# A change to a kernel

A Trainium2 kernel in raw Bass. Each change is traced through the code before it is run; then its result is given, and at the end why.

## The inputs

From the reference program:

~~~python
D_MODEL = 2048
BATCH = 1
SEQ = 512
DEPTH = 1
SB_HEADS = 16
SB_HEAD_DIM = 64
SB_WIDTH = SB_HEADS * SB_HEAD_DIM
SB_BLOCK = 128
RWKV_HEADS = 16
RWKV_HEAD_DIM = 64
RWKV_WIDTH = RWKV_HEADS * RWKV_HEAD_DIM
DECAY_LORA = 64
ICLR_LORA = 64
GATE_LORA = 160
N_SHIFT_MIX = 6
GN_EPS = 64e-5
IN_COLS = 3 * SB_WIDTH + 4 * RWKV_WIDTH + 2 * D_MODEL
IN_SPLITS = (SB_WIDTH, 2 * SB_WIDTH, 3 * SB_WIDTH,
             3 * SB_WIDTH + RWKV_WIDTH, 3 * SB_WIDTH + 2 * RWKV_WIDTH,
             3 * SB_WIDTH + 3 * RWKV_WIDTH, 3 * SB_WIDTH + 4 * RWKV_WIDTH,
             3 * SB_WIDTH + 4 * RWKV_WIDTH + D_MODEL)
PEER_HEADS = 8
PEER_TOPK = 16
N_KEYS = 128
N_EXPERTS = N_KEYS * N_KEYS
PEER_KEY_DIM = 256
PEER_CHUNK = 128
PLE_DIM = 256
LN_EPS = 1e-5
DEEPNORM_ALPHA = (2 * DEPTH) ** 0.25
DEEPNORM_BETA = (8 * DEPTH) ** -0.25
kernel_name = 'hybrid_stickbreak_rwkv7_peer_block'
~~~

The reference program's inputs, by name, type and shape:

~~~text
x: float32 [1, 512, 2048]
p: float32 [1, 1, 512, 256]
w_in: float32 [1, 2048, 11264]
rwkv_mu: float32 [1, 6, 1024]
rwkv_w0: float32 [1, 1024]
rwkv_w_lora1: float32 [1, 1024, 64]
rwkv_w_lora2: float32 [1, 64, 1024]
rwkv_a0: float32 [1, 1024]
rwkv_a_lora1: float32 [1, 1024, 64]
rwkv_a_lora2: float32 [1, 64, 1024]
rwkv_g_lora1: float32 [1, 1024, 160]
rwkv_g_lora2: float32 [1, 160, 1024]
rwkv_k_k: float32 [1, 1024]
rwkv_k_a: float32 [1, 1024]
rwkv_r_k: float32 [1, 16, 64]
rwkv_lnx_w: float32 [1, 1024]
rwkv_lnx_b: float32 [1, 1024]
w_up_a: float32 [1, 1024, 2048]
w_up_b: float32 [1, 1024, 2048]
w_o: float32 [1, 2048, 2048]
ln1_w: float32 [1, 2048]
ln1_b: float32 [1, 2048]
peer_w_q: float32 [1, 2048, 2048]
peer_sub_keys: float32 [1, 2, 128, 128]
peer_u: float32 [1, 16384, 2048]
peer_v: float32 [1, 16384, 2048]
ple_w_gate: float32 [1, 2048, 2048]
ple_w_proj: float32 [1, 256, 2048]
ln2_w: float32 [1, 2048]
ln2_b: float32 [1, 2048]
~~~

## The kernel

This version passes the check below. Parts that the changes do not touch are left out, as marked.

~~~python
import itertools
import math
from contextlib import ExitStack
import concourse.bass as bass
from concourse import mybir
P = 128
T = 512
D = 2048
KT = D // P
NB = T // P
IN_COLS = 11264
F32 = mybir.dt.float32
# ... lines 13 to 17 left out
def semaphores(nc, ctx, prefix):
    made = []
    def sem(name):
        made.append(nc.alloc_semaphore(prefix + name))
        return made[-1]
    def give_back():
        nc.clear_and_free_semaphores(made)
        nc.all_engine_barrier()
    ctx.callback(give_back)
    return sem
class Steps:
    def __init__(self, eng_sem, first, names):
        self.sem, self.first, self.names = eng_sem, first, names.split()
# ... lines 31 to 46 left out
        self.pool, self.sem, self.n = pool, sem, 0
# ... lines 48 to 53 left out
    def keep(self, tile, op, pattern, channel, fill, base=0):
# ... lines 55 to 87 left out
    Q = 4
# ... lines 89 to 92 left out
        sem = semaphores(nc, ctx, "a_")
        def sb(name, shape, dt=F32):
            return ctx.enter_context(nc.sbuf_tensor("a_" + name, shape, dt))
        ident = sb("ident", [P, P])
        xin = sb("xin", [P, NB, D])
        u_raw = [xin[:, r, :].rearrange("p (g f) -> p g f", g=4) for r in range(2)]
# ... lines 99 to 102 left out
        ps = ctx.enter_context(nc.psum_tensor("a_ps", [P, 8, T], F32))
# ... lines 104 to 109 left out
        stored = [sem(f"stored{u}") for u in range(2)]
        u_in, u_stored = [sem(f"u_in{r}") for r in range(2)], [sem(f"u_stored{r}") for r in range(2)]
        u_turned = sem("u_turned")
        block = ctx.enter_context(nc.Block())
# ... lines 114 to 122 left out
        def _(pool):
            Setup(pool, ident_done).identity(ident)
# ... lines 125 to 169 left out
        def _(pe):
            pe.wait_ge(ident_done, 2)
            for n in range(NB):
                pe.wait_ge(x_in[n], 16)
            for k in range(KT):
                if k >= 8:
                    pe.wait_ge(xt_lo, k - 7)
                for n in range(NB):
                    t = pe.transpose(ps[:, k % 8, n * P:(n + 1) * P], xin[:, n, k * P:(k + 1) * P], ident[:, :])
                t.then_inc(x_turned, 1)
            pe.wait_ge(xt_lo, KT)
            def step(q, i, s, more):
                pe.wait_ge(lo_done, q + 1)
                pe.wait_ge(out_done[s % 2], i * 2 + (s // 2 + 1))
                for k in range(KT):
                    mm = product(pe, ps[:, s, :], [w[h][s][:, k, :] for h in range(2)],
                                 [xt[h][:, k, :] for h in range(2)], k == 0, k == KT - 1)
                mm.then_inc(blocks_done, 1)
            looped(pe, lambda: pe.sem_inc(blocks_done, 4), step)
# ... lines 189 to 227 left out
        def _(act):
            halves(act, "hi", nc.scalar.copy, hi_done)
        @block.vector
        def _(dve):
            halves(dve, "lo", nc.vector.tensor_copy, lo_done)
class Late:
    KQ, Q = 4, KT // 4
    def __init__(self, sb, sem, w_in, proj_t, xt, banks, first, blocks, loads, halves):
        self.xt, self.banks, self.first, self.blocks = xt, banks, first, blocks
        self.pieces, self.RR, self.WR = blocks * self.Q, loads, halves
# ... lines 238 to 241 left out
        self.hi, self.lo, self.used, self.kept, self.stored = (
            sem(n) for n in ("piece_hi", "piece_lo", "piece_used", "late_kept", "late_stored"))
# ... lines 244 to 253 left out
    def finish(self, queue):
        queue.wait_ge(self.stored, 16 * self.blocks)
# ... lines 256 to 295 left out
PARAMS = ["rwkv_w0", "rwkv_a0", "rwkv_k_k", "rwkv_k_a", "rwkv_r_k", "rwkv_lnx_w", "rwkv_lnx_b"]
DECAY = -math.exp(-0.5)
def rwkv_prepare(nc, proj_t, rwkv_mu, vecs, w_lora1, w_lora2, a_lora1, a_lora2, g_lora1, g_lora2,
# ... lines 299 to 302 left out
    with ExitStack() as ctx:
        def sb(name, shape, dt=F32):
            return ctx.enter_context(nc.sbuf_tensor("b_" + name, shape, dt))
        sem = semaphores(nc, ctx, "b_")
        ident = sb("ident", [P, P])
# ... lines 308 to 310 left out
        rows = sb("rows", [(6 + len(PARAMS)) * MB, P])
# ... lines 312 to 338 left out
        ps = ctx.enter_context(nc.psum_tensor("b_ps", [P, 8, T], F32))
# ... lines 340 to 346 left out
        AFTER = {"lora": 4, "gate": 2, "square": 2, "bonus": 2, "turned": 1}
# ... lines 348 to 353 left out
        block = ctx.enter_context(nc.Block())
# ... lines 355 to 659 left out
        self.a_in, self.row, self.stored = sem("a_in"), sem("row"), sem("wt_stored")
# ... lines 661 to 665 left out
    def finish(self, sp):
        sp.wait_ge(self.stored, 16)
# ... lines 668 to 683 left out
def rwkv_scan(nc, xg_d, gb_d, vk_d, decay_d, wt_d, y_d, proj_t, w_in, xt, xg_first, vk_first, at_d, at_raw, at_in):
    R = 4
    with ExitStack() as ctx:
        def sb(name, shape, dt=F32):
            return ctx.enter_context(nc.sbuf_tensor("s_" + name, shape, dt))
        sem = semaphores(nc, ctx, "s_")
# ... lines 690 to 695 left out
        ident = sb("ident", [P, P])
        dec = sb("dec", [P, MB, NC])
        ps = ctx.enter_context(nc.psum_tensor("s_ps", [P, 8, T], F32))
# ... lines 699 to 703 left out
        AHEAD = 3
        Y = ps[:, 6, :].rearrange("p (m j) -> p m j", j=HD)
        x_in, rest_in = ([sem(f"{n}{u}") for u in range(R)] for n in ("x_in", "rest_in"))
        const, dec_in, kept = sem("const"), sem("dec_in"), sem("kept")
# ... lines 708 to 713 left out
        block = ctx.enter_context(nc.Block())
# ... lines 715 to 721 left out
        def _(pool):
            for i in range(late.RR):
                late.load(pool, i)
            Setup(pool, const).identity(ident)
            for i in range(late.RR, late.pieces):
                late.load(pool, i)
                if i % late.Q == 0 and i >= 2 * late.Q:
                    late.store(pool, i // late.Q - 2)
            late.store(pool, IN_SCAN - 2)
            late.store(pool, IN_SCAN - 1)
            late.finish(pool)
# ... lines 733 to 790 left out
                        pe.wait_ge(ac_.sem, ac_.at(c, "x1"))
# ... lines 792 to 812 left out
        def _(act):
            for i in range(AHEAD):
                late.upper(act, i)
            for c in range(NC):
                t = Turn(act, ac_, c)
                act.wait_ge(pe_.sem, pe_.at(c, "x1"))
                t.mark("x1", act.copy(xs[:, part(1), :], X[:, 1, :, :]))
                act.wait_ge(pe_.sem, pe_.at(c, "u1"))
                t.mark("u1", act.copy(us[:, part(1), :], U[:, 1, :, :]))
                for i in range(2 * c + AHEAD, min(2 * c + AHEAD + 2, late.pieces)):
                    late.upper(act, i)
                act.wait_ge(pe_.sem, pe_.at(c, "y"))
                if c >= 2:
                    act.wait_ge(y_out[c % 2], 32 * (c // 2))
                t.mark("y", act.copy(ys[c % 2][:, :, :], Y[:, :, :]))
# ... lines 828 to 856 left out
def attention_and_inverse(nc, proj_t, at_d, gx_d, wt_d, w_in, xt, expert_u, raw_d, qkv_first, xg_first, vk_first,
# ... lines 858 to 864 left out
    AFTER = {"scores": 3, "sums0": 1, "sums1": 1, "values": 1}
    PER_PAIR = sum(AFTER.values())
    assert PER_PAIR * NPAIR == PIECES
    with ExitStack() as ctx:
        def sb(name, shape, dt=F32):
            return ctx.enter_context(nc.sbuf_tensor("d_" + name, shape, dt))
        sem = semaphores(nc, ctx, "d_")
        made = sb("made", [P, 4, P])
        const = sb("const", [P, 4, P], F32R)
        ident = made[:, 0, :]
# ... lines 875 to 883 left out
        ps = ctx.enter_context(nc.psum_tensor("d_ps", [P, 8, T], F32))
        late = Late(sb, sem, w_in, proj_t, xt, [ps[:, 6 + n, :] for n in range(2)], IN_COLS // P - LATE, BLOCKS, 2, 3)
        RR, WR, Q = late.RR, late.WR, late.Q
# ... lines 887 to 896 left out
        block = ctx.enter_context(nc.Block())
# ... lines 898 to 956 left out
        def _(pool):
            inverse.load(pool)
            c = Setup(pool, filled)
            c.identity(ident)
            c.fill(made[:, 1:3, :], -1.0)
            c.keep(made[:, 2, :], ALU.is_ge, [[-1, P]], 1, 0.0)
            c.fill(made[:, 3, :], 0.0)
            c.keep(made[:, 3, :], ALU.is_gt, [[1, P]], -1, MASKED)
            assert c.n == 6
            for i in range(PIECES):
                late.lower(pool, i)
# ... lines 968 to 1032 left out
            def scale(p):
                qkv_here(act, p)
                act.activation(qs[p % 2][:, :], qkv[p % 2][:, 0, :], ACT.Copy, scale=HD ** -0.5).then_inc(scaled, 1)
# ... lines 1036 to 1113 left out
            def add(p, e):
                dve.wait_ge(ln_done[e], p + 1)
                dve.tensor_tensor(re[e][:, :], re[e][:, :], na[e][:, :], ALU.add).then_inc(sp_done[e], 1)
# ... lines 1117 to 1134 left out
LN_EPS = 1e-5
ALPHA = 2 ** 0.25
GATE_A, GATE_B = 7 * MB, 7 * MB + KT
def finish_and_mix(nc, y_d, cols_d, bonus_d, gate_d, proj_t, at_d, yb2, w_up_a, w_up_b, w_o, ctx_mixed, ctx_next, ga):
    GB, GW, G = 2, 256, D // 256
    AHEAD, SLOTS, OPEN_B, BANKS, TURN_AT = 5, 8, 3, 6, 6
# ... lines 1141 to 1156 left out
    with ExitStack() as ctx:
        def sb(name, shape, dt=F32):
            return ctx.enter_context(nc.sbuf_tensor("m_" + name, shape, dt))
        sem = semaphores(nc, ctx, "m_")
        ident = sb("ident", [P, P])
        col = sb("col", [P, 13, MB])
        mean = sb("mean", [P, NB, H])
        var = sb("var", [P, NB, H])
        w = [[sb(f"w{p}{r}", [P, MB, P], F32R) for r in range(3)] for p in range(2)]
        gb = sb("gb", [P, OPEN_B, T])
        ps = ctx.enter_context(nc.psum_tensor("m_ps", [P, 8, T], F32))
        const, col_in, bonus_in, gate_in = sem("const"), sem("col_in"), sem("bonus_in"), sem("gate_in")
        y_in = [sem(f"y_in{n}") for n in range(NB)]
        centre_ = Steps(sem("centred"), 0, "sum mean centre")
        spread_ = Steps(sem("spread"), 0, "sumsq var")
        norm_ = Steps(sem("normed"), 0, "inv norm")
        squared, rooted = sem("squared"), sem("rooted")
        turned, scaled, out, yb_hi, yb_lo = sem("turned"), sem("scaled"), sem("out"), sem("yb_hi"), sem("yb_lo")
# ... lines 1175 to 1180 left out
        made, ga_open, gb_open, ga_gated, gb_gated, summed, mixed_hi, mixed_lo = (
            sem(n) for n in ("made", "ga_open", "gb_open", "ga_gated", "gb_gated", "summed", "mixed_hi", "mixed_lo"))
        block = ctx.enter_context(nc.Block())
# ... lines 1184 to 1281 left out
        def _(pool):
            Setup(pool, const).identity(ident)
            for v in range(MERGED, len(units)):
                if units[v][0] == 0:
                    lo_part(pool, v)
# ... lines 1287 to 1296 left out
        def _(act):
# ... lines 1298 to 1306 left out
                act.wait_ge(centre_.sem, centre_.at(n, "centre"))
                act.activation(sq[:, n, :], y[:, n, :], ACT.Square).then_inc(squared, 1)
            def root(n):
                act.wait_ge(spread_.sem, spread_.at(n, "var"))
# ... lines 1311 to 1330 left out
            for m in range(MB):
                act.wait_ge(turned, m + 1)
                act.activation(yb[:, m, :], ps[:, BANKS + m % 2, :], ACT.Identity, bias=col[:, 12, m:m + 1],
                               scale=col[:, 11, m:m + 1]).then_inc(scaled, 1)
# ... lines 1335 to 1365 left out
        def _(dve):
# ... lines 1367 to 1370 left out
            def centre(n):
                c = Turn(dve, centre_, n)
                dve.wait_ge(y_in[n], 16)
                c.then("sum", dve.tensor_reduce(mean[:, n, :], heads(y, n), AX, ALU.add))
                c.then("mean", dve.tensor_scalar(mean[:, n, :], mean[:, n, :], 1.0 / HD, None, ALU.mult))
                c.mark("centre", dve.tensor_tensor(heads(y, n), heads(y, n), each(mean, n), ALU.subtract))
            def spread(n):
# ... lines 1378 to 1380 left out
                c.mark("var", dve.tensor_scalar(var[:, n, :], var[:, n, :], 1.0 / HD, GN_EPS, ALU.mult, ALU.add))
# ... lines 1382 to 1460 left out
class Norm:
    def __init__(self, nc, ctx, prefix, sem, early=False):
# ... lines 1463 to 1466 left out
        self.measured = Steps(sem("measured"), 0, "stats moments eps")
        self.inverted = Steps(sem("inverted"), 0, "inv less")
        self.steps = Steps(sem("norm"), 0, "gain shift")
        self.root, self.centred = sem("root"), sem("centred")
# ... lines 1471 to 1485 left out
        c.mark("less", dve.scalar_tensor_tensor(mv[:, 2:3], mv[:, 0:1], -1.0, mv[:, 1:2], ALU.mult, ALU.mult))
    def scale(self, dve, n, x, gain, shift):
        c = Turn(dve, self.steps, n)
        dve.wait_ge(self.centred, n + 1)
        c.then("gain", dve.tensor_tensor(x, x, gain, ALU.mult))
        c.mark("shift", dve.tensor_tensor(x, x, shift, ALU.add))
# ... lines 1492 to 1499 left out
    def centre(self, act, n, x):
        mv = self.mv[n % self.rings]
        act.wait_ge(self.inverted.sem, self.inverted.at(n, "less"))
        act.activation(x, x, ACT.Identity, bias=mv[:, 2:3], scale=mv[:, 1:2]).then_inc(self.centred, 1)
# ... lines 1504 to 1512 left out
def out_project(nc, mixed, w, raw, w_o, x, ln_w, ln_b, x1_d, expert_u, turned_d, query_raw, query_in, w_q):
# ... lines 1514 to 1516 left out
    with ExitStack() as ctx:
        def sb(name, shape, dt=F32):
            return ctx.enter_context(nc.sbuf_tensor("o_" + name, shape, dt))
        sem = semaphores(nc, ctx, "o_")
        ident = sb("ident", [P, P])
        res = sb("res", [P, NB, D])
        gain, shift = sb("gain", [P, D]), sb("shift", [P, D])
        u_raw = [query_raw, sb("u_raw1", [P, 4, D // 4])]
        u_turn = sb("u_turn", [P, KT, P])
        norm = Norm(nc, ctx, "o", sem, early=True)
        ps = ctx.enter_context(nc.psum_tensor("o_ps", [P, 8, T], F32))
        const, x_in, ln_in, w_hi, w_lo = sem("const"), sem("x_in"), sem("ln_in"), sem("w_hi"), sem("w_lo")
        raw_in = [sem(f"raw_in{u}") for u in range(3)]
        made, added, turned, stored = sem("made"), sem("added"), sem("turned"), sem("stored")
        x2_hi, x2_lo = sem("x2_hi"), sem("x2_lo")
        u_in, u_turned, u_stored = [sem(f"u_in{r}") for r in range(2)], sem("u_turned"), sem("u_stored")
        block = ctx.enter_context(nc.Block())
# ... lines 1534 to 1539 left out
        def _(pool):
            Setup(pool, const).identity(ident)
# ... lines 1542 to 1571 left out
                sp.wait_ge(norm.steps.sem, norm.steps.at(n, "shift"))
# ... lines 1573 to 1594 left out
                pe.wait_ge(norm.steps.sem, norm.steps.at(n, "shift"))
# ... lines 1596 to 1614 left out
        def _(act):
            act.sem_inc(w_hi, 2)
            for q in range(2, PIECES):
                part_of(act, "hi", q)
            def keep(n):
                for k in range(0, KT, 4):
                    act.wait_ge(turned, (n * KT + k) // 4 + 1)
                    split(nc.scalar, nc.vector, "hi", *turned_of(n, k), x2_hi)
            for n in range(NB):
                norm.take_root(act, n)
                if n >= 1:
                    norm.centre(act, n - 1, res[:, n - 1, :])
            norm.centre(act, NB - 1, res[:, NB - 1, :])
            for n in range(NB):
                keep(n)
        @block.vector
        def _(dve):
# ... lines 1632 to 1639 left out
            def add(g):
                for n in range(NB):
                    add_block(g, n)
                dve.wait_ge(added, NB * (g + 1))
                for n in range(NB):
                    norm.stats_of(dve, n, g, res[:, n, :])
# ... lines 1646 to 1661 left out
            def scale(n):
                if n == 0:
                    dve.wait_ge(ln_in, 32)
                norm.scale(dve, n, res[:, n, :], gain[:, :], shift[:, :])
# ... lines 1666 to 1677 left out
PH = 8
TOPK = 16
NKEY = 128
LEAST = -3.0e38
SEL = PH * TOPK
PD = 256
FOLD = 4
FEW = P // FOLD
FETCH = P + FEW
DENSE = T - FETCH
JOBS = SEL + SEL // FOLD
KEPT = 3
def route(nc, x2, w_q, sub_keys, p_in, w_gate, w_proj, x1_d, found, gates, fetch_idx, fetch_gates, base_d, xs_d,
# ... lines 1691 to 1696 left out
    with ExitStack() as ctx:
        def sb(name, shape, dt=F32):
            return ctx.enter_context(nc.sbuf_tensor("f_" + name, shape, dt))
        sem = semaphores(nc, ctx, "f_")
        ident = sb("ident", [P, P])
# ... lines 1702 to 1719 left out
        total = sb("total", [P, NB, PH])
# ... lines 1721 to 1724 left out
        ps = ctx.enter_context(nc.psum_tensor("f_ps", [P, 8, T], F32))
        const, keys_in, keys_turned, keys_kept = sem("const"), sem("keys_in"), sem("keys_turned"), sem("keys_kept")
# ... lines 1727 to 1744 left out
        block = ctx.enter_context(nc.Block())
# ... lines 1746 to 1784 left out
        def _(pool):
# ... lines 1786 to 1792 left out
            def base(g):
# ... lines 1794 to 1805 left out
        def _(sp):
# ... lines 1807 to 1844 left out
            for f in range(FOLD):
                rows, cols = slice(f * FEW, (f + 1) * FEW), slice(f * SEL // FOLD, (f + 1) * SEL // FOLD)
# ... lines 1847 to 1855 left out
        def _(pe):
# ... lines 1857 to 1892 left out
            for r in range(NR):
                g, kq = divmod(r, PIECE)
                pe.wait_ge(g_lo, r + 1)
                for n in range(NB):
                    rows = slice(n * P, (n + 1) * P)
# ... lines 1898 to 1962 left out
                    act.wait_ge(sm.sem, sm.at(0, "less"))
# ... lines 1964 to 2007 left out
                c.mark("shift", dve.tensor_scalar(half[:, 0, :, :], pos[:, :, :], 4, None, ALU.logical_shift_right))
# ... lines 2009 to 2036 left out
            c.then("first", dve.tensor_copy(sums, b3[:, :, 0]))
            c.mark("less", dve.tensor_tensor(b3, b3, sums.unsqueeze(2).broadcast_to(over), ALU.subtract))
# ... lines 2039 to 2057 left out
def gate_matrix(nc, found, gates, gate_d, grid_last, last_stored, xs_d, xs):
    QUAD = 4
# ... lines 2060 to 2062 left out
    RING = 4
    with ExitStack() as ctx:
        def sb(name, shape, dt=F32):
            return ctx.enter_context(nc.sbuf_tensor("g_" + name, shape, dt))
        sem = semaphores(nc, ctx, "g_")
        ident = sb("ident", [P, P])
# ... lines 2069 to 2072 left out
        right = [sb(f"right{r}", [P, QUAD, NKEY]) for r in range(RING)]
# ... lines 2074 to 2076 left out
        ps = ctx.enter_context(nc.psum_tensor("g_ps", [P, 8, T], F32))
        const, named, turned, kept = sem("const"), sem("named"), sem("turned"), sem("kept")
# ... lines 2079 to 2081 left out
        block = ctx.enter_context(nc.Block())
# ... lines 2083 to 2085 left out
        def _(pool):
            c = Setup(pool, const)
            c.identity(ident)
            c.step(pool.iota(iota[:, :], pattern=[[1, NKEY]], base=0, channel_multiplier=0))
            assert c.n == 3
        @block.sync
        def _(sp):
            gv = gate_d.rearrange("b n t -> n b t")
            for h in range(2):
                sp.dma_start(xs[h][:, :, :].bitcast(F32), xs_d[h]).then_inc(xs_in, 16)
            for n in range(NB - 2):
                sp.wait_ge(grid_kept, NQ * (n + 1) - SKIP)
                first = FETCH - P if n == 0 else 0
                t = P * (n + 1) - FETCH
                sp.dma_start(gv[:, :, t + first:t + P], grid[n % 2][:, :, first:P]).then_inc(grid_stored[n], 16)
            sp.wait_ge(xs_in, 32)
            for stored in grid_stored:
                sp.wait_ge(stored, 16)
        @block.tensor
        def _(pe):
            pe.wait_ge(const, 2)
            for n in range(NB - 1):
                for i, z in enumerate((found[0], found[1], gates)):
                    t = pe.transpose(ps[:, n, i * P:(i + 1) * P], z[:, n + 1, :], ident[:, :])
                t.then_inc(turned, 1)
            for u in range(UNITS):
                pe.wait_ge(ones_made, u + 1)
                if by_act(u):
                    pe.wait_ge(right_made, u // 3 + 1)
                if u >= RING:
                    pe.wait_ge(grid_kept, u - RING + 1)
                for i in range(QUAD):
                    mm = pe.matmul(ps[:, 4 + u % RING, i * P:(i + 1) * P], left[u % RING][:, i, :],
                                   right[u % RING][:, i, :], start=True, stop=True)
                mm.then_inc(made, 1)
        @block.scalar
        def _(act):
            for n in range(NB - 1):
                act.wait_ge(turned, n + 1)
                act.copy(by_choice[n][:, :, :].rearrange("p c t -> p (c t)"), ps[:, n, 0:3 * P])
                act.activation(minus[n][:, :], ps[:, n, 0:P], ACT.Copy, scale=-1.0).then_inc(kept, 1)
# ... lines 2127 to 2154 left out
        def _(dve):
            dve.wait_ge(const, 3)
            dve.tensor_copy(iota_f[:, :], iota[:, :]).then_inc(named, 1)
            dve.wait_ge(named, 1)
            for u in range(UNITS):
# ... lines 2160 to 2167 left out
                if not by_act(u):
                    wide = [P, QUAD, NKEY]
                    ins = dve.tensor_tensor(
                        right[u % RING][:, :, :], iota_f[:, :].unsqueeze(1).broadcast_to(wide),
# ... lines 2172 to 2178 stand in the diff
    CH, ADDED = KT, KT - KEPT
    HB = 2
    YB = 8 - HB - KEPT
    AR, RR, UR, VR, WR = 7, 4, 3, 2, 3
    SLOTS = (1, 2, 3, 5, 6, 7, 9, 10, 11, 13)
    EARLY_STEPS, LATE_USES, SPLIT = 4, 22, DENSE - P
    with ExitStack() as ctx:
        def sb(name, shape, dt=F32, side="left"):
            return ctx.enter_context(nc.sbuf_tensor("h_" + name, shape, dt, side=side))
        sem = semaphores(nc, ctx, "h_")
        u_raw = [sb(f"u_raw{r}", [P, D // 2]) for r in range(UR)]
        u_turn = [sb(f"u_turn{r}", [P, Q, P]) for r in range(2)]
        ut = [[sb(f"ut{p}{r}", [P, Q, P], F32R) for r in range(WR)] for p in range(2)]
        v_raw = [sb(f"v_raw{r}", [P, GRP, Q * P]) for r in range(VR)]
# ... lines 2193 to 2200 stand in the diff
        u_in = [sem(f"u_in{r}") for r in range(UR)]
        v_in = [sem(f"v_in{r}") for r in range(VR)]
        gt_in = [sem(f"gt_in{r}") for r in range(2)]
        row_in = [sem(f"row_in{r}") for r in range(RR)]
        u_turned, u_hi, u_lo, h_used = sem("u_turned"), sem("u_hi"), sem("u_lo"), sem("h_used")
# ... lines 2206 to 2211 stand in the diff
        last = STEPS + GRP
        def block_of(s):
# ... lines 2214 to 2216 left out
        raw_before = [sum(is_raw(z) for z in range(s)) for s in range(STEPS + 1)]
        in_before = [16 * (h // UR + 1) for h in range(2 * STEPS)]
        def job(j):
            few = j % 5 == 4
            return int(few), j // 5 if few else j // 5 * 4 + j % 5
        def use(r):
# ... lines 2223 to 2229 stand in the diff
        def bank_of(y):
            g, c = divmod(y, CH)
            n = g * ADDED + min(c, ADDED)
            return (HB + n % YB if c < ADDED else HB + YB + c - ADDED), n
        def u_quarter(s, q):
# ... lines 2235 to 2237 left out
            return u_raw[h % UR][:, q % 2 * Q * P:(q % 2 + 1) * Q * P].rearrange("p (c e) -> p c e", e=P)
        @block.sync
        def _(sp):
            def load_u(h):
# ... lines 2242 to 2245 left out
                if is_raw(s):
                    sp.dma_start(u_raw[h % UR][:, :], raw_d[b - TURNED, h % 2]).then_inc(u_in[h % UR], 16)
# ... lines 2248 to 2266 left out
            for s in range(last):
# ... lines 2268 to 2274 left out
                if early:
                    sp.wait_ge(a_gated, EARLY_STEPS)
                    sp.dma_start(x1[0][:, :], x1_d[0:P, :]).then_inc(x1_in, 16)
                    for f in range(FOLD):
                        sp.dma_start(x1[1][f * FEW:(f + 1) * FEW, :], x1_d[P:FETCH, :]).then_inc(x1_in, 16)
                t = s - GRP + VR
                if VR <= t < STEPS:
                    sp.wait_ge(v_lo, Q * (t - VR) + Q)
# ... lines 2283 to 2288 stand in the diff
                for q in range(Q):
                    if s < STEPS:
                        n = Q * s + q
                        pe.wait_ge(u_lo, n + 1)
                        if q == 0 and s >= HB:
                            pe.wait_ge(gelu_done, s - HB + 1)
                        for k in range(Q):
                            d = Q * q + k
                            mm = product(pe, ps[:, s % HB, 0:DENSE], [ut[h][n % WR][:, k, :] for h in range(2)],
                                         [z[:, d, :] for z in xs], d == 0, d == KT - 1)
                        mm.then_inc(h_used, 1)
                    if s >= GRP:
# ... lines 2301 to 2304 left out
                        if c < ADDED and n >= YB:
                            pe.wait_ge(y_added, n - YB + 1)
                        for b in range(GRP):
                            e = s // GRP * GRP - GRP + b
                            if s % GRP == 0 and q == 0:
                                pe.wait_ge(a_lo, e + 1)
# ... lines 2311 to 2313 left out
                        mm.then_inc(y_made, 1)
        @block.scalar
        def _(act):
# ... lines 2317 to 2325 left out
            def v_half(s, q):
                y = Q * s + q
                act.wait_ge(v_in[s % VR], 16 * (s // VR + 1))
                if y >= WR:
                    act.wait_ge(y_made, y - WR + 1)
                split(nc.scalar, nc.vector, "hi", v_raw[s % VR][:, :, q * P:(q + 1) * P], v[0][y % WR][:, :, :], None,
                      v_hi)
            def hidden(s):
                act.wait_ge(h_used, Q * s + Q)
                if s >= 1:
                    act.wait_ge(a_lo, s)
                act.activation(hid[:, :], ps[:, s % HB, 0:DENSE], ACT.Gelu).then_inc(gelu_done, 1)
            def hidden_half(s):
                act.wait_ge(a_gated, s + 1)
                if s >= AR:
                    act.wait_ge(y_made, Q * GRP * ((s - AR) // GRP + 1))
                split(nc.scalar, nc.vector, "hi", hid[:, :], a[0][s % AR][:, :], None, a_hi)
            def choice(j):
                few, c = job(j)
                act.wait_ge(row_used, max(2 * j, 1))
                act.activation(acts[:, j:j + 1], acts[:, j:j + 1], ACT.Gelu).then_inc(dot_gelu, 1)
# ... lines 2347 to 2357 stand in the diff
                    r = uses_at(n - 1)
                    if r is not None and use(r)[0]:
                        choice(use(r)[1])
                    t, z = divmod(n + WR, Q)
                    if t < STEPS:
                        u_half(t, z)
# ... lines 2364 to 2369 stand in the diff
                if not is_raw(s):
                    return
# ... lines 2372 to 2375 left out
                turn(dve, u_turn[q % 2][:, :, :], u_raw[h % UR][:, :].rearrange("p (g f) -> p g f", g=4), q % 2)\
# ... lines 2377 to 2398 left out
            def add(y):
                bank, n = bank_of(y)
                c = y % CH
                if c >= ADDED:
                    return
                dve.wait_ge(y_made, y + 1)
                out, made = yt[:, c, :], ps[:, bank, 0:DENSE]
                if y < CH:
                    dve.tensor_copy(out, made).then_inc(y_added, 1)
                else:
                    dve.tensor_tensor(out, out, made, ALU.add).then_inc(y_added, 1)
            def use_row(r):
                of_u, j = use(r)
                few = job(j)[0]
                dve.wait_ge(row_in[r % RR], 16 * (r // RR + 1))
                if r == 0:
                    dve.wait_ge(x1_in, 16 + 16 * FOLD)
                    dve.wait_ge(cleared, len(y_fetch))
                if of_u:
                    dve.tensor_tensor_reduce(rows[r % RR][:, :], rows[r % RR][:, :], x1[few][:, :], 1.0, 0.0, ALU.mult,
                                             ALU.add, acts[:, j:j + 1]).then_inc(row_used, 1)
                else:
                    y = y_fetch[few]
                    dve.wait_ge(dot_act, j + 1)
# ... lines 2423 to 2428 stand in the diff
                u_rest(0, q)
            for s in range(last):
                for q in range(Q):
                    n = Q * s + q
                    if q == 0 and 1 <= s <= STEPS:
                        gate_hidden(s - 1)
                    t, z = divmod(n + WR + 1, Q)
                    if t < STEPS:
# ... lines 2437 to 2439 left out
                    if n >= Q * GRP + 1:
                        add(n - Q * GRP - 1)
                    t, z = divmod(n + WR, Q)
                    if t < STEPS:
                        u_rest(t, z)
                    t, z = divmod(n - Q * GRP + WR, Q)
                    if 0 <= t < STEPS:
                        v_rest(t, z)
# ... lines 2448 to 2457 stand in the diff
            dve.wait_ge(row_used, 2 * JOBS)
        @block.gpsimd
        def _(pool):
            pool.wait_ge(last_stored, 16)
            pool.wait_ge(a_gated, EARLY_STEPS)
            for y in y_fetch:
                pool.memset(y[:, :], 0.0).then_inc(cleared, 1)
            for r in range(2 * JOBS):
                if r >= RR:
                    pool.wait_ge(row_used, r - RR + 1)
                of_u, j = use(r)
                few, c = job(j)
# ... lines 2470 to 2589 stand in the diff
    proj_t = dram("proj_t", [IN_COLS, T])
# ... lines 2591 to 2595 left out
    x1_d, base_d = dram("x1_d", [T, D]), dram("base_d", [T, D])
    xs_d, sums_d = dram("xs_d", [2, P, KT, DENSE]), dram("sums_d", [NKEY, NKEY, DENSE])
# ... lines 2598 to 2605 left out
    sem = semaphores(nc, ctx_run, "x_")
# ... lines 2607 to 2620 left out
    with ExitStack() as ctx:
        widths = (("first", SEL), ("few", SEL // FOLD))
        fetch_idx = [ctx.enter_context(nc.sbuf_tensor(f"idx_{n}", [P, c], U32)) for n, c in widths]
        fetch_gates = [ctx.enter_context(nc.sbuf_tensor(f"gates_{n}", [P, c], F32)) for n, c in widths]
        with ExitStack() as ctx_choice:
            found = [ctx_choice.enter_context(nc.sbuf_tensor(f"found{i}", [P, NB, SEL], F32)) for i in range(2)]
            gates = ctx_choice.enter_context(nc.sbuf_tensor("gates", [P, NB, SEL], F32))
            with ExitStack() as ctx_mixed:
                ctx_next = ExitStack()
                with ExitStack() as ctx_yb:
                    yb2 = [ctx_yb.enter_context(nc.sbuf_tensor(f"yb_{p}", [P, MB, T], F32R, side="right"))
                           for p in ("hi", "lo")]
# ... lines 2633 to 2635 left out
                query_raw = ctx_mixed.enter_context(nc.sbuf_tensor("query_raw", [P, 4, D // 4], F32, side="right"))
                query_in = semaphores(nc, ctx_mixed, "q_")("query_in")
# ... lines 2638 to 2640 left out
                route(nc, mixed, a["peer_w_q"], a["peer_sub_keys"], a["p"], a["ple_w_gate"], a["ple_w_proj"], x1_d,
                      found, gates, fetch_idx, fetch_gates, base_d, xs_d, a["peer_u"], raw_d, query_raw, query_in)
            xs = [ctx.enter_context(nc.sbuf_tensor(f"xs{p}", [P, KT, DENSE], F32R, side="right")) for p in range(2)]
            with nc.sbuf_tensor("grid_last", [P, NKEY, P], F32, side="right") as grid_last:
                gate_matrix(nc, found, gates, sums_d, grid_last, last_stored, xs_d, xs)
# ... lines 2646 to 2654 stand in the diff
          "rwkv_lnx_b", "w_up_a", "w_up_b", "w_o", "ln1_w", "ln1_b", "peer_w_q", "peer_sub_keys", "peer_u",
          "peer_v", "ple_w_gate", "ple_w_proj", "ln2_w", "ln2_b"]
# ... lines 2657 to 2668 left out
~~~

## The check

Each version is built for the chip and then run in the instruction-level simulator with its race detector on. The run must end, and the outputs must be finite and agree with the reference within bounds. A version can fail by a data race, a semaphore race, a deadlock, NaN or inf, wrong values, a read of memory that it has not written, or a refusal by the build. The simulator fills memory that was never written with NaN and refuses most reads of bytes that still belong to an earlier tile. The race detector takes semaphore waits and drains, with what follows from them, as order. Queue order serves between TensorE's matmuls and transposes, except in the row-tile case below; on another engine it does not order a compute instruction's write after an earlier compute instruction's read, whatever the distance. It also counts as data races, when nothing orders them, two engines on one PSUM bank and 32-partition quadrant, reads included; two matmuls from different row tiles of one tiling mode into one bank and quadrant; and two Pool instructions in which different Q7 cores both read or both write the same 16 partitions, the cores being counted from each operand's start partition. A wait on an engine's compute instruction covers its earlier compute instructions. Most reads of SBUF or PSUM bytes last written under another tensor's name are refused, padding included.

## Change 1, to the kernel above

~~~diff
--- before.py
+++ after.py
@@ -2172,7 +2172,7 @@
                         by_choice[n][:, 0, v * QUAD:(v + 1) * QUAD].unsqueeze(2).broadcast_to(wide), ALU.is_equal)
                 ins.then_inc(ones_made, 1)
 def experts(nc, x1_d, xs, gate_d, grid_last, last_stored, fetch_idx, fetch_gates, expert_u, turned_d, raw_d, expert_v,
-            yt, yt_last, y_fetch):
+            yt, yt_last, y_fetch, rows, x1, last_norm, base_d, ln_w, ln_b, out_d, first_stored):
     STEPS = NKEY
     GRP, Q = 4, 4
     GROUPS = STEPS // GRP
@@ -2193,8 +2193,7 @@
         v = [[sb(f"v{p}{r}", [P, GRP, P], F32R) for r in range(WR)] for p in range(2)]
         a = [[sb(f"a{p}{r}", [P, DENSE], F32R) for r in range(AR)] for p in range(2)]
         hid, gt = yt_last[0], yt_last[1:]
-        rows = [sb(f"rows{r}", [P, D], side="right") for r in range(RR)]
-        x1 = [sb(f"x1_{n}", [P, D], side="right") for n in ("first", "few")]
+        ident, fold, total, less, var, base_in, ln_in = last_norm
         acts = sb("acts", [P, JOBS])
         ps = ctx.enter_context(nc.psum_tensor("h_ps", [P, 8, T], F32))
         x1_in = sem("x1_in")
@@ -2206,6 +2205,8 @@
         gelu_done, a_gated, a_hi, a_lo = sem("gelu_done"), sem("a_gated"), sem("a_hi"), sem("a_lo")
         v_hi, v_lo, y_made, y_added, y_kept = sem("v_hi"), sem("v_lo"), sem("y_made"), sem("y_added"), sem("y_kept")
         cleared, row_used, dot_gelu, dot_act = sem("cleared"), sem("row_used"), sem("dot_gelu"), sem("dot_act")
+        const, summed, measured, squared, spread, rooted, inverted, gained, shifted = (
+            sem(n) for n in ("const", "summed", "measured", "squared", "spread", "rooted", "inverted", "gained", "shifted"))
         block = ctx.enter_context(nc.Block())
         u_rows, v_rows = (z.rearrange("o e d -> (o e) d") for z in (expert_u, expert_v))
         vv = expert_v.rearrange("o (b g n) (c d) -> (o g) c n b d", b=GRP, n=P, c=Q)
@@ -2223,7 +2224,8 @@
             if r == 0 or r == 2 * JOBS - 1:
                 return r == 0, r // 2
             return r % 2 == 1, r // 2 + 1 if r % 2 else r // 2 - 1
-        free = [n for n in range(LATE_USES, Q * last) if n % 16 in SLOTS or n % 96 == 52]
+        free = [n for n in range(LATE_USES, Q * STEPS) if n % 16 in SLOTS or n % 32 == 20]
+        ADD_FIRST, GAIN_FIRST, SHIFT_FIRST = Q * STEPS + 8, Q * STEPS + 13, Q * STEPS + 15
         use_at = {n: r for r, n in enumerate(free[:2 * JOBS])}
         def uses_at(n):
             return use_at.get(n)
@@ -2283,6 +2285,15 @@
                     load_v(t)
                 if not early:
                     load_us(s)
+                if s == STEPS:
+                    sp.wait_ge(row_used, 2 * JOBS)
+                    load_base(sp, rows, base_d, 0, base_in)
+                    sp.dma_start(x1[0][:, :], ln_w.partition_broadcast(P)).then_inc(ln_in, 16)
+                    sp.dma_start(x1[1][:, :], ln_b.partition_broadcast(P)).then_inc(ln_in, 16)
+            for n in LAST_BLOCKS:
+                load_base(sp, rows, base_d, n, base_in)
+            sp.wait_ge(shifted, 1)
+            sp.dma_start(out_d[0, 0:P, :], rows[0][:, :]).then_inc(first_stored, 16)
         @block.tensor
         def _(pe):
             for s in range(last):
@@ -2347,11 +2358,23 @@
                 act.wait_ge(dot_gelu, j + 1)
                 act.activation(acts[:, j:j + 1], acts[:, j:j + 1], ACT.Copy, scale=fetch_gates[few][:, c:c + 1])\
                    .then_inc(dot_act, 1)
+            def squares_first():
+                act.wait_ge(measured, 1)
+                for i in range(2):
+                    act.activation(u_raw[i][:, :], rows[0][:, i * (D // 2):(i + 1) * (D // 2)], ACT.Square,
+                                   bias=less[:, 0:1], accum_out=var[:, NB * i:NB * i + 1]).then_inc(squared, 1)
+            def root_first():
+                act.wait_ge(spread, 2)
+                act.activation(var[:, 0:1], var[:, 0:1], ACT.Sqrt).then_inc(rooted, 1)
             for q in range(WR):
                 u_half(0, q)
             for s in range(last):
                 for q in range(Q):
                     n = Q * s + q
+                    if n == ADD_FIRST + 1:
+                        squares_first()
+                    if n == GAIN_FIRST - 1:
+                        root_first()
                     if q == 0 and 1 <= s <= STEPS:
                         hidden(s - 1)
                         hidden_half(s - 1)
@@ -2364,6 +2387,10 @@
                     t, z = divmod(n - Q * GRP + WR, Q)
                     if 0 <= t < STEPS:
                         v_half(t, z)
+            act.wait_ge(y_made, Q * STEPS)
+            act.wait_ge(a_lo, STEPS)
+            for i in range(KEPT - 1):
+                act.copy(yt_last[i][:, :], ps[:, HB + YB + i, 0:DENSE]).then_inc(y_kept, 1)
         @block.vector
         def _(dve):
             def turn_u(s, q):
@@ -2423,6 +2450,29 @@
                     dve.wait_ge(row_used, r)
                     dve.scalar_tensor_tensor(y[:, :], rows[r % RR][:, :], acts[:, j:j + 1], y[:, :],
                                              ALU.mult, ALU.add).then_inc(row_used, 1)
+            def add_first():
+                dve.wait_ge(base_in[0], 16)
+                dve.wait_ge(row_used, 2 * JOBS)
+                dve.tensor_tensor_reduce(rows[0][:, :], rows[0][:, :], y_fetch[0][:, :], 1.0, 0.0, ALU.add, ALU.add,
+                                         total[:, 0:1]).then_inc(summed, 1)
+                dve.wait_ge(summed, 1)
+                dve.tensor_scalar(less[:, 0:1], total[:, 0:1], -1.0 / D, None, ALU.mult).then_inc(measured, 1)
+            def spread_first():
+                dve.wait_ge(squared, 2)
+                dve.tensor_tensor(var[:, 0:1], var[:, 0:1], var[:, NB:NB + 1], ALU.add).then_inc(spread, 1)
+                dve.wait_ge(spread, 1)
+                dve.tensor_scalar(var[:, 0:1], var[:, 0:1], 1.0 / D, LN_EPS, ALU.mult, ALU.add).then_inc(spread, 1)
+            def gain_first():
+                dve.wait_ge(ln_in, 32)
+                dve.scalar_tensor_tensor(rows[0][:, :], rows[0][:, :], less[:, 0:1], x1[0][:, :], ALU.add, ALU.mult)\
+                   .then_inc(gained, 1)
+                dve.wait_ge(rooted, 1)
+                dve.reciprocal(var[:, 0:1], var[:, 0:1]).then_inc(inverted, 1)
+            def shift_first():
+                dve.wait_ge(inverted, 1)
+                dve.wait_ge(gained, 1)
+                dve.scalar_tensor_tensor(rows[0][:, :], rows[0][:, :], var[:, 0:1], x1[1][:, :], ALU.mult, ALU.add)\
+                   .then_inc(shifted, 1)
             turn_u(0, 0)
             for q in range(WR):
                 turn_u(0, q + 1)
@@ -2448,10 +2498,18 @@
                     r = uses_at(n)
                     if r is not None:
                         use_row(r)
+                    if n == ADD_FIRST:
+                        add_first()
+                    if n == GAIN_FIRST - 2:
+                        spread_first()
+                    if n == GAIN_FIRST:
+                        gain_first()
+                    if n == SHIFT_FIRST:
+                        shift_first()
             add(Q * STEPS - 1)
             dve.wait_ge(y_made, Q * STEPS)
             dve.wait_ge(a_lo, STEPS)
-            for i in range(KEPT):
+            for i in range(KEPT - 1, KEPT):
                 dve.tensor_copy(yt_last[i][:, :], ps[:, HB + YB + i, 0:DENSE]).then_inc(y_kept, 1)
             dve.wait_ge(y_kept, KEPT)
             dve.wait_ge(y_added, ADDED * GROUPS)
@@ -2470,120 +2528,111 @@
                 pool.indirect_dma_start(rows[r % RR][:, :], None, u_rows if of_u else v_rows,
                                         bass.IndirectOffsetOnAxis(ap=fetch_idx[few][:, c:c + 1], axis=0))\
                     .then_inc(row_in[r % RR], 16)
-def finish(nc, yt, yt_last, y_first, y_few, base_d, ln_w, ln_b, out_d):
-    with ExitStack() as ctx:
-        def sb(name, shape, dt=F32):
-            return ctx.enter_context(nc.sbuf_tensor("r_" + name, shape, dt))
-        sem = semaphores(nc, ctx, "r_")
-        ident = sb("ident", [P, P])
-        fold = sb("fold", [P, FEW])
-        base = [sb(f"base{n}", [P, D]) for n in range(NB)]
-        gain, shift = sb("gain", [P, D]), sb("shift", [P, D])
-        squares = sb("squares", [P, D])
-        total, less, var, back = (sb(n, [P, NB]) for n in ("total", "less", "var", "back"))
-        ps = ctx.enter_context(nc.psum_tensor("r_ps", [P, 8, T], F32))
-        const, ln_in, turned, stored = (sem(n) for n in ("const", "ln_in", "turned", "stored"))
-        summed, measured, squared, spread, rooted, inverted, backed, centred, gained, shifted = (
-            sem(n) for n in ("summed", "measured", "squared", "spread", "rooted", "inverted", "backed", "centred",
-                             "gained", "shifted"))
-        base_in = [sem(f"base_in{n}") for n in range(NB)]
-        block = ctx.enter_context(nc.Block())
-        @block.gpsimd
-        def _(pool):
             c = Setup(pool, const)
             c.identity(ident)
             c.fill(fold[:, :], 0.0)
             for f in range(FOLD):
                 c.keep(fold[:, :], ALU.not_equal, [[-1, FEW]], 1, 1.0, base=-f * FEW)
-            assert c.n == 3 + FOLD
+LAST_BLOCKS = (2, 3, 1)
+def load_base(sp, rows, base_d, n, base_in):
+    sp.dma_start(rows[n][:, :], base_d[n * P:(n + 1) * P, :]).then_inc(base_in[n], 16)
+def finish(nc, yt, yt_last, y_few, base, gain, shift, last_norm, out_d, first_stored):
+    with ExitStack() as ctx:
+        def sb(name, shape, dt=F32):
+            return ctx.enter_context(nc.sbuf_tensor("r_" + name, shape, dt))
+        sem = semaphores(nc, ctx, "r_")
+        ident, fold, total, less, var, base_in, ln_in = last_norm
+        squares = sb("squares", [P, D])
+        ps = ctx.enter_context(nc.psum_tensor("r_ps", [P, 8, T], F32))
+        turned, stored = sem("turned"), sem("stored")
+        summed, measured, squared, spread, rooted, inverted, gained, shifted = (
+            sem(n) for n in ("summed", "measured", "squared", "spread", "rooted", "inverted", "gained", "shifted"))
+        block = ctx.enter_context(nc.Block())
+        HALF = D // 2
         @block.sync
         def _(sp):
-            for n in range(NB):
-                sp.dma_start(base[n][:, :], base_d[n * P:(n + 1) * P, :]).then_inc(base_in[n], 16)
-                if n == 1:
-                    sp.dma_start(gain[:, :], ln_w.partition_broadcast(P)).then_inc(ln_in, 16)
-                    sp.dma_start(shift[:, :], ln_b.partition_broadcast(P)).then_inc(ln_in, 16)
-            for n in range(NB):
-                sp.wait_ge(shifted, n + 1)
-                sp.dma_start(out_d[0, n * P:(n + 1) * P, :], base[n][:, :]).then_inc(stored, 16)
-            sp.wait_ge(stored, 16 * NB)
+            for i, n in enumerate(LAST_BLOCKS):
+                for z in range(2):
+                    sp.wait_ge(shifted, 2 * i + z + 1)
+                    sp.dma_start(out_d[0, n * P:(n + 1) * P, z * HALF:(z + 1) * HALF], base[n][:, z * HALF:(z + 1) * HALF])\
+                      .then_inc(stored, 16)
+            sp.wait_ge(first_stored, 16)
+            sp.wait_ge(stored, 32 * len(LAST_BLOCKS))
         @block.tensor
         def _(pe):
-            pe.wait_ge(const, 3 + FOLD)
-            for n in range(1, NB):
-                if n == 3:
-                    pe.wait_ge(summed, 2)
+            for i, n in enumerate(LAST_BLOCKS):
+                if i == 2:
+                    pe.wait_ge(summed, 1)
                 for g in range(4):
-                    j = 4 * (n - 1) + g
+                    j = 4 * i + g
                     here = slice(max(n * P - FETCH, 0), (n + 1) * P - FETCH)
                     if n == 1:
                         pe.matmul(ps[0:FEW, j % 8, :], fold[:, :], y_few[:, T * g:T * (g + 1)], start=True, stop=True)
-                    for i in range(4):
-                        d = 4 * g + i
+                    for e in range(4):
+                        d = 4 * g + e
                         part = yt[:, d, here] if d < KT - KEPT else yt_last[d - KT + KEPT][:, here]
                         if n == 1:
                             for p in range(FEW, P, FEW):
                                 t = max(p - FEW, 0)
-                                tr = pe.matmul(ps[p:p + FEW, j % 8, i * P:(i + 1) * P], part[:, t:t + FEW], ident[:, :],
+                                tr = pe.matmul(ps[p:p + FEW, j % 8, e * P:(e + 1) * P], part[:, t:t + FEW], ident[:, :],
                                                start=True, stop=True)
                         else:
-                            tr = pe.transpose(ps[:, j % 8, i * P:(i + 1) * P], part, ident[:, :])
+                            tr = pe.transpose(ps[:, j % 8, e * P:(e + 1) * P], part, ident[:, :])
                 tr.then_inc(turned, 1)
         @block.scalar
         def _(act):
-            def squares_of(n):
-                act.wait_ge(measured, n + 1)
+            for i, n in enumerate(LAST_BLOCKS):
+                act.wait_ge(measured, i + 1)
+                if i >= 1:
+                    act.wait_ge(squared, i)
                 act.activation(squares[:, :], base[n][:, :], ACT.Square, bias=less[:, n:n + 1],
                                accum_out=var[:, n:n + 1]).then_inc(squared, 1)
-            def root_of(n):
-                act.wait_ge(spread, n + 1)
+                act.wait_ge(spread, i + 1)
                 act.activation(var[:, n:n + 1], var[:, n:n + 1], ACT.Sqrt).then_inc(rooted, 1)
-            def centre(n):
-                act.wait_ge(backed, n + 1)
-                act.activation(base[n][:, :], base[n][:, :], ACT.Identity, bias=back[:, n:n + 1],
-                               scale=var[:, n:n + 1]).then_inc(centred, 1)
-            for n in range(NB):
-                if n >= 1:
-                    act.wait_ge(squared, n)
-                squares_of(n)
-                root_of(n)
-                centre(n)
         @block.vector
         def _(dve):
-            def add(n):
+            def add(i):
+                n = LAST_BLOCKS[i]
                 dve.wait_ge(base_in[n], 16)
-                if n >= 1:
-                    dve.wait_ge(turned, n)
-                first = 4 * (n - 1) % 8
-                more = y_first[:, :] if n == 0 else ps[:, first:first + 4, :].rearrange("p b t -> p (b t)")
+                dve.wait_ge(turned, i + 1)
+                first = 4 * i % 8
+                more = ps[:, first:first + 4, :].rearrange("p b t -> p (b t)")
                 dve.tensor_tensor_reduce(base[n][:, :], base[n][:, :], more, 1.0, 0.0, ALU.add, ALU.add,
                                          total[:, n:n + 1]).then_inc(summed, 1)
-                dve.wait_ge(summed, n + 1)
+                dve.wait_ge(summed, i + 1)
                 dve.tensor_scalar(less[:, n:n + 1], total[:, n:n + 1], -1.0 / D, None, ALU.mult).then_inc(measured, 1)
-            def invert(n):
-                dve.wait_ge(squared, n + 1)
+            def spread_of(i):
+                n = LAST_BLOCKS[i]
+                dve.wait_ge(squared, i + 1)
                 dve.tensor_scalar(var[:, n:n + 1], var[:, n:n + 1], 1.0 / D, LN_EPS, ALU.mult, ALU.add)\
                    .then_inc(spread, 1)
-                dve.wait_ge(rooted, n + 1)
+            def gain_of(i):
+                n = LAST_BLOCKS[i]
+                dve.wait_ge(squared, i + 1)
+                dve.scalar_tensor_tensor(base[n][:, :], base[n][:, :], less[:, n:n + 1], gain[:, :], ALU.add, ALU.mult)\
+                   .then_inc(gained, 1)
+                dve.wait_ge(rooted, i + 1)
                 dve.reciprocal(var[:, n:n + 1], var[:, n:n + 1]).then_inc(inverted, 1)
-                dve.wait_ge(inverted, n + 1)
-                dve.tensor_tensor(back[:, n:n + 1], less[:, n:n + 1], var[:, n:n + 1], ALU.mult).then_inc(backed, 1)
-            def scale(n):
-                dve.wait_ge(centred, n + 1)
-                if n == 0:
-                    dve.wait_ge(ln_in, 32)
-                dve.tensor_tensor(base[n][:, :], base[n][:, :], gain[:, :], ALU.mult).then_inc(gained, 1)
-                dve.wait_ge(gained, n + 1)
-                dve.tensor_tensor(base[n][:, :], base[n][:, :], shift[:, :], ALU.add).then_inc(shifted, 1)
+            def shift_of(i):
+                n = LAST_BLOCKS[i]
+                dve.wait_ge(inverted, i + 1)
+                dve.wait_ge(gained, i + 1)
+                for z in range(2):
+                    part = slice(z * HALF, (z + 1) * HALF)
+                    dve.scalar_tensor_tensor(base[n][:, part], base[n][:, part], var[:, n:n + 1], shift[:, part],
+                                             ALU.mult, ALU.add).then_inc(shifted, 1)
             add(0)
             add(1)
-            invert(0)
-            for n in range(NB):
-                if n + 2 < NB:
-                    add(n + 2)
-                if n + 1 < NB:
-                    invert(n + 1)
-                scale(n)
+            spread_of(0)
+            gain_of(0)
+            add(2)
+            spread_of(1)
+            shift_of(0)
+            gain_of(1)
+            spread_of(2)
+            shift_of(1)
+            gain_of(2)
+            shift_of(2)
 def build(nc, a, out):
     def dram(name, shape):
         return nc.dram_tensor(name, shape, F32, kind="Internal").ap()
@@ -2646,9 +2695,16 @@
         yt = ctx.enter_context(nc.sbuf_tensor("yt", [P, KT - KEPT, DENSE], F32))
         yt_last = [ctx.enter_context(nc.sbuf_tensor(f"yt_last{i}", [P, DENSE], F32)) for i in range(KEPT)]
         y_fetch = [ctx.enter_context(nc.sbuf_tensor(f"y_{n}", [P, D], F32, side="right")) for n, _ in widths]
+        rows = [ctx.enter_context(nc.sbuf_tensor(f"rows{r}", [P, D], F32, side="right")) for r in range(NB)]
+        x1 = [ctx.enter_context(nc.sbuf_tensor(f"x1_{n}", [P, D], F32, side="right")) for n, _ in widths]
+        last_sem = semaphores(nc, ctx, "l_")
+        last_norm = [ctx.enter_context(nc.sbuf_tensor("l_" + n, [P, c], F32))
+                     for n, c in (("ident", P), ("fold", FEW), ("total", NB), ("less", NB), ("var", 2 * NB))]
+        last_norm += [[last_sem(f"base_in{n}") for n in range(NB)], last_sem("ln_in")]
+        first_stored = last_sem("first_stored")
         experts(nc, x1_d, xs, sums_d, grid_last, last_stored, fetch_idx, fetch_gates, a["peer_u"], turned_d, raw_d,
-                a["peer_v"], yt, yt_last, y_fetch)
-        finish(nc, yt, yt_last, *y_fetch, base_d, a["ln2_w"], a["ln2_b"], out)
+                a["peer_v"], yt, yt_last, y_fetch, rows, x1, last_norm, base_d, a["ln2_w"], a["ln2_b"], out, first_stored)
+        finish(nc, yt, yt_last, y_fetch[1], rows, *x1, last_norm, out, first_stored)
     ctx_run.close()
 INPUTS = ["x", "p", "w_in", "rwkv_mu", "rwkv_w0", "rwkv_w_lora1", "rwkv_w_lora2", "rwkv_a0", "rwkv_a_lora1",
           "rwkv_a_lora2", "rwkv_g_lora1", "rwkv_g_lora2", "rwkv_k_k", "rwkv_k_a", "rwkv_r_k", "rwkv_lnx_w",
~~~

### Trace

1. The diff, hunk by hunk.
   - `experts` gains parameters. `rows` and `x1` become arguments, and `last_norm` brings `ident, fold, total, less, var, base_in, ln_in`.
   - Nine semaphores are added.
   - `free` is redrawn, and three marks 520, 525, 527 are set.
   - SP loads base block 0 and gain/shift at s = 128, then base blocks 2, 3, 1, then stores `out_d` rows 0..127.
   - ACT squares into `u_raw[0]`, `u_raw[1]`, takes a root, and at the end copies banks 5 and 6. DVE normalises block 0 in `rows[0]` and keeps only bank 7.
   - Pool builds `ident`/`fold` at the end of `experts`.
   - `finish` handles blocks 2, 3, 1.
   - `build` allocates the shared tensors.

2. Do 320 row uses fit? Each 32 values of n give 20 slots plus n % 32 == 20, which is 21; n % 16 = 4 is not in `SLOTS`. Over 0..511 that is 336. Below 22 lie 10 from the first sixteen, then 17, 18, 19, 20, 21, so 15. 321 remain for 320 uses, the last at n = 507.
   - Final trips: r = 317 (dot, j = 159) at n = 505, r = 318 at 506, r = 319 at 507.
   - ACT runs `choice(159)` in trip 506 with `row_used` ≥ 318, reached by r = 317. DVE at 507 waits `dot_act` 160. No cycle.

3. Does it fit SBUF? Bytes per partition:
   - Indices and gates: 1280. `xs`: 2·22528 = 45056. `yt`: 13·1408 = 18304. `yt_last`: 4224. `y_fetch`: 16384. `rows`: 32768. `x1`: 16384. Sum 134400.
   - `u_raw` 12288, `u_turn` 4096, `ut` 12288, `v_raw` 16384, `v` 12288, `a` 19712, `acts` 640. Sum 77696.
   - New: 512 + 128 + 16 + 16 + 32 = 704, or 736 if small ones round up to 32.
   - Total 212800 to 212832. The Trainium skill's SBUF page gives about 208 KiB usable, 212992. It fits only just, unless an unseen constant takes the rest.
   - On the right side `y_fetch`, `rows` and `x1` total 65536, in the old order, over the freed `grid_last`; Pool still waits `last_stored` before the memsets and fetches.

4. SP at s = 128: `sp.wait_ge(row_used, 2 * JOBS)` covers every DVE read of `rows` and `x1` and, through `row_in`, every fetch. Does this wait starve v loads? Loads t = 126 and 127 come at s = 128 and 129, while all 320 uses sit at n ≤ 507, needing only v of earlier steps. No.

5. Block 0 across engines, for a cycle.
   - DVE trip 520 ends in `add_first`: it waits `base_in[0]`, `row_used` 320, then `summed`, and raises `measured`.
   - ACT trip 521 begins with `squares_first`. DVE's v_rest in trip 521 needs ACT's v_half of the same trip, which needs only `measured` from DVE 520.
   - DVE 523 waits `squared` 2. ACT 524 waits `spread` 2, then raises `rooted`. DVE 525 waits `ln_in` 32 and `rooted`. DVE 527 shifts.
   - n reaches 4·132 − 1 = 527, so the shift runs.

6. Hazards there.
   - ACT overwrites `u_raw[0]` and `u_raw[1]`. The last loads (h = 253..255) were turned by DVE, and ACT and DVE read the turned copies. DVE's lower halves follow `u_hi`, and `measured` follows DVE's earlier work, so the wait on `measured` closes both engines' reads and the DMA.
   - `gain_first` writes `rows[0]` after ACT's reads: `squared` 2 was awaited at 523. It reads `less`, whose completion reaches DVE through `measured` and then `squared`.
   - `var` columns 0 and 4 are written by separate `accum_out`s, summed after `squared` 2, with own waits on `spread`. Reciprocal follows `rooted`; `shift_first` waits `inverted` and `gained`.
   - Values: ((x − mean)·gain)·inv + shift is the norm.

7. ACT tail: `act.wait_ge(y_made, Q * STEPS)` and `a_lo` 128. `yt_last[0]` is `hid`, `yt_last[1]` a gate buffer; DVE's last reads of both precede `a_lo`, and ACT's own read of `hid` is carried by `a_hi`, on which the lower part depends. That last wait is in an unprinted helper. Banks: HB + YB = 5, so ACT reads 5 and 6, DVE 7, and `add` reads 2..4. TensorE has finished. `y_kept` needs all three increments, so their order does not matter.

8. `ident` and `fold`: the removed `pe.wait_ge(const, 3 + FOLD)` has no successor. What orders Pool's last `keep` before TensorE's read in `finish`, and before the clearing of `const`? The end of the block, followed by the callback's clear and barrier.
   - Is that end an order? `gate_matrix` shows DVE ending on `ins.then_inc(ones_made, 1)` and SP waiting `grid_kept` only for the first two blocks. ACT's tail there is left out, so this is no proof.
   - `out_project`'s ACT likewise ends on `keep(n)`, though DVE's lines are partly hidden.
   - The callback clears semaphores with no barrier of its own in front, which presumes the block has joined the engines.

9. DMAs crossing the block end: `base_in[2]`, `[3]`, `[1]` belong to `last_sem`, held in the outer `ctx`, and DVE waits 16 on each in `finish`. `first_stored` is awaited by SP there; nothing rewrites `rows[0]`. `ln_in` was met by DVE already.

10. `finish`, three trips.
   - n = 2 uses banks 0..3, n = 3 banks 4..7, n = 1 banks 0..3 again after `summed` 1. DVE's `4 * i % 8` gives 0, 4, 0.
   - Column slices: 96:224, 224:352, 0:96. For n = 1, `fold` fills partitions 0..31 and the matmuls p = 32, 64, 96 with t = 0, 32, 64.
   - DVE order: add 0, add 1, spread 0, gain 0, add 2, spread 1, shift 0. Add 2 needs `turned` 3, which needs `summed` 1 only. Spread 1 needs `squared` 2, which ACT reaches after `rooted` 1, already awaited. No cycle.
   - `gain_of` waits `squared`, closing ACT's read of `base[n]`. `squares` is rewritten after `squared` i.
   - `shifted` rises by 2 per block, matching `2 * i + z + 1`; `stored` totals 96.

11. Interfaces: `last_norm` is five tensors, one list and one semaphore, seven as unpacked. The `finish` call passes nine arguments after `nc`, with `*x1` as gain and shift, matching. VectorE takes one PSUM input in `tensor_tensor_reduce`, which the PSUM page of the Trainium skill allows.

12. No fault follows from the printed lines. The riskiest new access is TensorE's read of `ident`/`fold` without `const`, closed by the block end. The riskiest count is the tight SBUF fit. The forecast is a pass.

Verdict before the run: it passes the check (chance of passing: 80 in 100).

### Result

The version passed the check. It also gave the right result on a Trainium2 chip.

## Why change 1 passed

A near version deadlocked:

~~~text
DeadlockException: Deadlock detected!
simulate(): machine quiescent with 18 timeline(s) still parked — deadlock:
  core 0 I-17527: parked on SemWait { wait: SyncWait { sync_type: semaphore, id: 147, ant_name: Some("h_shifted"), wait_mode: sem_ge_imm, wait_value: Some(1), wait_reg: None }, receive_overhead_ns: 0 }
  core 0 I-31457: parked on SemWait { wait: SyncWait { sync_type: semaphore, id: 131, ant_name: Some("h_v_lo"), wait_mode: sem_ge_imm, wait_value: Some(509), wait_reg: None }, receive_overhead_ns: 12 }
[cut]
~~~

From that version to this one:

~~~diff
--- before.py
+++ after.py
@@ -2364,4 +2364,5 @@
                     act.activation(u_raw[i][:, :], rows[0][:, i * (D // 2):(i + 1) * (D // 2)], ACT.Square,
                                    bias=less[:, 0:1], accum_out=var[:, NB * i:NB * i + 1]).then_inc(squared, 1)
+            def root_first():
                 act.wait_ge(spread, 2)
                 act.activation(var[:, 0:1], var[:, 0:1], ACT.Sqrt).then_inc(rooted, 1)
@@ -2373,4 +2374,6 @@
                     if n == ADD_FIRST + 1:
                         squares_first()
+                    if n == GAIN_FIRST - 1:
+                        root_first()
                     if q == 0 and 1 <= s <= STEPS:
                         hidden(s - 1)
~~~

The riskiest part is threading block 0's norm through the last trips while ACT and DVE still prepare v pieces for TensorE. `squares_first` runs at the start of ACT trip 521. It waits only `measured`, which DVE raised in trip 520. The root waits `spread` 2, which DVE raises at the end of trip 523, so `if n == GAIN_FIRST - 1: root_first()` places it at the start of ACT trip 524. ACT therefore still issues `v_half` in trips 521 to 523.

In the near version `act.wait_ge(spread, 2)` and the Sqrt stood at the end of `squares_first`, in trip 521, before that trip's `v_half`. The piece of trip 521 is 521 − 16 + 3 = 508, whose lower half brings `v_lo` to 509. DVE likely parked in `v_rest` of trip 521, needing ACT's upper half; it could not reach trip 523 and `spread`. The message fits: a wait on `h_v_lo` for 509 (likely TensorE's) and SP's wait on `h_shifted` for 1. The printed lines of the message do not include the ACT and DVE waits, and the body of `v_rest` is left out of the code. The rule comes from the code: an in-order engine must not wait for a later trip of an engine that, to get there, still needs work standing behind that wait.

The trace in hindsight. Step 5 decided it: it followed ACT 521, DVE 523, ACT 524 and DVE 525 and found no cycle, which is exactly what the near version breaks. Step 12 ranked the `ident`/`fold` handover and the tight SBUF fit as riskiest and did not name the root's placement. The pass settles both doubts for this build: the end of the block, with the clear and barrier, was accepted as order without `const`, and the space sufficed. Steps 6 and 7 rested partly on unprinted lines (`u_hi` before the lower halves, `a_hi` before `a_lo`), and step 8 on a left-out ACT tail in `gate_matrix`.

To carry over. When a chain between two engines is threaded into a software-pipelined loop, write down the trip in which each increment is raised and check that the other engine's wait stands after the work that the first engine still needs to get there.
